# A change to a kernel

A Trainium2 kernel in raw Bass. Each change is traced through the code before it is run; then its result is given, and at the end why.

## The inputs

From the reference program:

~~~python
D_MODEL = 1024
BATCH = 1
SEQ = 256
DEPTH = 2
HEAD_DIM = 64
HEADS_PER_GROUP = 8
DILATION_GROUPS = ((128, 1), (512, 4), (2048, 16))
N_GROUPS = len(DILATION_GROUPS)
ATTN_WIDTH = N_GROUPS * HEADS_PER_GROUP * HEAD_DIM
ATTN_OUT_WIDTH = HEADS_PER_GROUP * HEAD_DIM
CONV_CH = D_MODEL
CONV_WIDTH = 31
D_FF = ((8 * D_MODEL // 3 + 255) // 256) * 256
IN_WIDTH = 3 * ATTN_WIDTH + 2 * CONV_CH + 2 * D_MODEL
ROPE_THETA = 10000.0
Q_BLOCK = 128
EPS = 1e-6
NEG = -1e30
MIX_WIDTH = D_MODEL
FOURIER_WIDTH = MIX_WIDTH // 2
N_HEADS = (MIX_WIDTH - FOURIER_WIDTH) // HEAD_DIM
N_KV_HEADS = 2
KV_GROUP = N_HEADS // N_KV_HEADS
WINDOW = 128
BLOCK = 128
D_FF_2 = 2816
CONV_WIDTH_2 = 3
Q_COLS = N_HEADS * HEAD_DIM
KV_COLS = N_KV_HEADS * HEAD_DIM
IN_COLS = FOURIER_WIDTH + Q_COLS + 2 * KV_COLS
_drawn_inputs = setup_inputs
def setup_inputs(seed=0):
    out = dict(first_inputs(seed))
    for name, value in second_inputs(seed + 1).items():
        if name != "x":
            out[name + "_2"] = value
    return out
def setup_inputs(seed=0):
    import zlib
    import numpy as np
    out = dict(_drawn_inputs(seed))
    spreads = {}
    factors = {'ffn1_norm': 3.976,
     'mix_norm': 4.738,
     'q_norm': 8.0,
     'k_norm': 8.0,
     'conv_ln_g': 3.813,
     'conv_ln_b': 3.227,
     'ffn2_norm': 4.735,
     'norm1_2': 3.7,
     'b_fourier_2': 3.787,
     'q_norm_2': 8.0,
     'k_norm_2': 8.0,
     'sink_2': 8.0,
     'g_fourier_out_2': 6.17,
     'g_attn_out_2': 5.374,
     'norm2_2': 5.554,
     'conv_b_2': 5.508}
    for name, (base, spread) in spreads.items():
        noise = np.random.default_rng([zlib.crc32(name.encode()), seed]).standard_normal(out[name].shape)
        drawn = base * np.exp(spread * noise) if base else spread * noise
        out[name] = __import__('jax').numpy.asarray(drawn.astype(out[name].dtype))
    for name, factor in factors.items():
        out[name] = (out[name] * factor).astype(out[name].dtype)
    return out
~~~

## The kernel

This version passes the check below. Parts that the changes do not touch are left out, as marked.

~~~python
import math
import numpy as np
import concourse.bass as bass
from concourse import mybir
F32 = mybir.dt.float32
F32R = mybir.dt.float32r
ALU = mybir.AluOpType
ACT = mybir.ActivationFunctionType
AX = mybir.AxisListType
P = 128
D = 1024
S = 256
KT = D // P
L = 2
DFF = 2816
JT = DFF // P
# ... lines 17 to 20 left out
TAPS = 31
HALF = TAPS // 2
EPS = 1e-6
NEG = -1e30
TAPS_GLU, TAPS_QK, TAPS_V, TAPS_HEAD = 7, 6, 8, 16
SLOTS = 3
# ... lines 27 to 40 left out
FFN2_0 = WOUT0 + 8
# ... lines 42 to 52 left out
P1 = {}
P2 = {}
def _columns(table, spec):
    at = 0
    for name, n in spec:
        table[name] = at
        at += n
    return at
NP1 = _columns(P1, [("ffn1", 8), ("mix", 8), ("ffn2", 8), ("final", 8), ("glu_b", 16), ("qk_b", 24),
                    ("gate_b", 16), ("qk_g", 6), ("conv_w", 8 * TAPS), ("conv_b", 8), ("ln_g", 8),
                    ("ln_b", 8), ("proj_b", 8)])
NP2 = _columns(P2, [("norm1", 8), ("q_g", 1), ("k_g", 1), ("sink", 8), ("four_b", 4), ("four_g", 4),
# ... lines 65 to 71 stand in the diff
GATE_BANKS = (2, 7)
# ... lines 73 to 85 left out
ADDED = tuple(range(QK0, QK0 + 12)) + tuple(range(GATE0, GATE0 + 6))
ADDED_IN = tuple(sum(c % SLOTS == s for c in ADDED) for s in range(SLOTS))
# ... lines 88 to 91 left out
class Count:
# ... lines 93 to 96 left out
    def at(self, name, ahead=0):
        v = self.n.get(name, 0) + ahead
        for reg, per in self.loops:
            if per.get(name, 0):
                v = reg * per[name] + v
        return v
    def up(self, name, k=1):
        self.n[name] = self.n.get(name, 0) + k
        self.followed.add(name)
        return self.at(name)
    def enter(self, reg, per):
        self.loops.append((reg, per))
        before = dict(self.n), self.followed
# ... lines 110 to 112 left out
        before = dict(self.n), self.followed
# ... lines 114 to 118 left out
    def leave(self, before, times):
        _, per = self.loops.pop()
        before, outer = before
# ... lines 122 to 127 left out
_FFN_LOOP = dict(hi=3, lo=3, pe=3, slot=3, load0=16, load1=16, load2=16, half=1, up=2, silu=2, prod=2,
                 hidhi=2, hid=2)
PER_FFN1 = dict(_FFN_LOOP)
# ... lines 131 to 134 left out
def _ffns(n):
    return dict(half=n * (PAIRS - 1), up=n * JT, silu=n * JT, prod=n * JT, hidhi=n * JT, hid=n * JT,
# ... lines 137 to 147 stand in the diff
    o=4, yc=4, asq=4, asum=1, astat=1, astd=1, uhi=2, uh=2, dft=1, ghi=4, g=4, seq=1, fhi=2, f=2, yf=2, fsum=1, fstat=1,
    fstd=1, mf=4, mixhi=4, mixh=4, wo=1, tap0=JT, conv3=JT, link=1 + 2 * 2 + 3 + 1 + 8 + 1 + 2 + 1 + 2 + 1 + 1 + JT)
class Semaphores:
    NAMES = ("const", "prmld", "gains", "xld0", "xld1", "xld2", "xld3", "load0a", "hi0a", "lo0a", "bv", "mask1", "mask2",
             "spread2", "hi", "lo", "pe", "x", "sq", "stat", "std", "h32", "hhi", "h", "prm", "silu", "prod", "hidhi", "hid",
             "half", "sig", "u", "z", "zg", "turn0", "turn1", "turn2", "zsq", "qstat", "qvar", "qstd", "qrstd", "qbc", "bg", "rot",
# ... lines 154 to 160 stand in the diff
    state = {"at": -(-nc.sbuf_base // 64) * 64}
    def sb(name, shape, dt, at=None):
        size = int(np.prod(shape[1:])) * 4
        if at is None:
            at = state["at"]
            state["at"] += -(-size // 64) * 64
        return nc.alloc_sbuf_tensor_at(name, shape, dt, offset=at)
# ... lines 168 to 172 left out
    h_lo = sb("h_lo", [P, KT, S], F32R)
# ... lines 174 to 179 stand in the diff
    prm_all = sb("prm_all", [P, L * (NP1 + NP2)], F32)
    prm = sb("prm", [P, max(NP1, NP2)], F32)
    qk_bg = sb("qk_bg", [P, 4 * QK_CHUNKS], F32)
    gate_hb = sb("gate_hb", [P, 16], F32)
    std = sb("std", [P, 2, S], F32)
    rstd = sb("rstd", [P, 2, S], F32)
    small = sb("small", [P, 96], F32)
    at_a = state["at"]
# ... lines 188 to 190 left out
    at_v = state["at"]
    v_sb = sb("v", [P, 2, GROUPS * 512], F32)
    hid_hi = sb("hid_hi", [P, 2, S], F32R, at_v)
    hid_lo = sb("hid_lo", [P, 2, S], F32R, at_v + 2048)
    silu_t = sb("silu_t", [P, 2, S], F32, at_v + 4096)
# ... lines 196 to 201 stand in the diff
    n_lo = sb("n_lo", [P, KT, S], F32R, at_u + KT * S * 4)
# ... lines 203 to 217 left out
    last_hi = sb("last_hi", [P, 2, S], F32R, at_t)
    last_lo = sb("last_lo", [P, 2, S], F32R, at_t + 2048)
    end_hi = sb("end_hi", [P, 2, S], F32R, at_t + 4096)
    end_lo = sb("end_lo", [P, 2, S], F32R, at_t + 6144)
# ... lines 222 to 228 left out
    epsv = sb("epsv", [P, S], F32, at_a + 14336)
    pt2 = sb("pt2", [P, 2, 4, P], F32, at_a + 16384)
    ya = sb("ya", [P, 4, S], F32, at_a + 20480)
# ... lines 232 to 237 stand in the diff
    c3 = sb("c3", [P, 2, 2, S], F32, at_a + 6144)
    g_hi = sb("g_hi", [P, 2, 2, 512], F32R, at_u)
    g_lo = sb("g_lo", [P, 2, 2, 512], F32R, at_u + 8192)
    yf = sb("yf", [P, 4, S], F32, at_u + 16384)
# ... lines 242 to 244 left out
    psum = nc.alloc_psum_tensor("bank", [P, 8, 512], F32)
    bank = [psum[:, i, :] for i in range(8)]
    ident = const[:, C["ident"]:C["ident"] + P]
# ... lines 248 to 254 stand in the diff
        return t.rearrange("p (j s) -> p j s", j=2)
    def natural(t):
        return t.rearrange("p (i e) -> p e i", e=2)
    def evens_first(t):
        return t.rearrange("p (e i) -> p e i", e=2)
    def sp_program(sp):
        cnt = Count({})
        def chunk(c, src, half):
            sp.wait_ge(sem["lo"], cnt.up("lo"))
            w = CW // 2 if half else CW
            sp.dma_start(raw[:, c % SLOTS, 0:w], src[:, 0:w]).then_inc(load[c % SLOTS], 16)
# ... lines 266 to 322 left out
    def pe_program(pe):
        cnt = Count(dict(lo=SLOTS))
        first = {}
        mm = nc.tensor.matmul
        def mm3(out, w_hi, w_lo, a_hi, a_lo, start=False):
# ... lines 328 to 330 left out
        def take(name, k=1):
            pe.wait_ge(sem[name], cnt.up(name, k))
        def tile(part, c, i, n=P):
            return part[:, c % SLOTS, i * P:i * P + n]
        def gates_and_values(t):
# ... lines 336 to 338 left out
            for k in range(KT):
# ... lines 340 to 347 left out
                for j in range(2):
# ... lines 349 to 355 stand in the diff
                take("lo")
            for k in range(nk):
                if by_halves and k == KT // 2:
                    take("lo")
                if added and k == KT // 2:
# ... lines 361 to 382 stand in the diff
            mm(bank[7][:, 0:S], ones, xsq[:, 0, :], start=True, stop=True).then_inc(sem["stat"], 1)
# ... lines 384 to 386 left out
        def down(c, first=False, of_hi=hid_hi, of_lo=hid_lo):
            take("lo")
            for k in range(2):
                take("hid")
# ... lines 391 to 397 stand in the diff
                for k in range(2):
# ... lines 399 to 413 stand in the diff
                pairs(cb + (4 if early else 3), bank[1], 0, KT, n_hi, n_lo, True)
                if not early:
                    down(cb + 4, first)
            pairs(cb, bank[0], 0, KT, n_hi, n_lo, True, ready="h", by_halves=by_halves)
            pairs(cb + 1, bank[1], 0, KT, n_hi, n_lo, True, stat_after=4 if by_halves else 2 if early else 3)
            cnt.up("sq", 4)
            times = PAIRS - 3 if early else PAIRS - 4
            two_tiles(True)
            with pe.Fori(0, times) as i:
                before = cnt.enter(i, per)
                two_tiles(False)
                cnt.leave(before, times)
            if early:
                c = cb + FFN_CHUNKS - 4
                take("up")
                pairs(c, bank[0], 0, KT, n_hi, n_lo, True)
# ... lines 430 to 436 stand in the diff
                    take("up")
# ... lines 438 to 444 stand in the diff
                take("z")
# ... lines 446 to 453 left out
            for c in spread_at(i):
                if c == 0:
                    take("qrstd")
                if c >= 2:
                    pe.wait_ge(sem["qk"], first["qk"] + c - 1)
# ... lines 459 to 507 left out
        def value_chunk(j, c, a_hi_all, a_lo_all, ready=None):
            g = j // 2
            take("lo")
            for k in range(4):
# ... lines 512 to 514 left out
                for st in range(2):
                    a_hi, a_lo = (t[:, kt, st * P:(st + 1) * P] for t in (a_hi_all, a_lo_all))
# ... lines 517 to 519 left out
        def both_stats():
            take("ssum")
            mm(bank[7][:, 0:S], ones, xsq[:, 0, :], start=True, stop=True)
            for st in range(2):
                last = mm(bank[6][:, st:st + 1], xsq[:, 0, st * P:(st + 1) * P], ones[:, 0:1], start=True, stop=True)
# ... lines 525 to 533 stand in the diff
                if j == 1:
# ... lines 535 to 585 left out
            for p in range(4):
                if p >= 2:
                    pe.wait_ge(sem["mix"], cnt.at("mix", p - 1))
                for e in range(2):
                    pairs(PROJ0 + 4 + 2 * p + e, bank[4 + p % 2], 4 * e, 4, s_hi, s_lo, e == 0,
# ... lines 591 to 597 stand in the diff
                for k in range(k0, k1):
                    if ready and k % 2 == 0:
# ... lines 600 to 628 left out
            last.then_inc(sem["stat"], 1)
# ... lines 630 to 686 left out
        def attention(h, quarter):
# ... lines 688 to 693 left out
            elif quarter == 4:
                values2(h)
# ... lines 696 to 703 stand in the diff
                    take("h")
                last = mm3(bank[0][:, 0:S], tile(hi, B_K, k), tile(lo, B_K, k), n_hi[:, k, :], n_lo[:, k, :], start=(k == 0))
            last.then_inc(sem["pe"], 1)
            def in_q0(quarter):
                if quarter == 2:
                    raw_stats()
# ... lines 710 to 721 stand in the diff
                    last = mm3(bank[0][:, st * P:(st + 1) * P], a_hi, a_lo, tile(hi, B_V, k), tile(lo, B_V, k),
# ... lines 723 to 751 left out
        def dft_part(c, k, st):
            a_hi, a_lo = (t[:, k, st * P:(st + 1) * P] for t in (f_hi, f_lo))
# ... lines 754 to 812 left out
                    mm(bank[4][:, 0:S], ones, ysq[:, 0, :], start=True, stop=True).then_inc(sem["fstat"], 1)
# ... lines 814 to 829 left out
                last.then_inc(sem["wo" if m == 0 else "pe"], 1)
# ... lines 831 to 845 left out
    def act_program(act):
        cnt = Count(dict(pe=SLOTS))
        now = {"x": x, "wide": sq}
        fn = nc.scalar.activation
        def take(name, k=1):
            act.wait_ge(sem[name], cnt.up(name, k))
        def split(c, half=False, added=False):
# ... lines 853 to 857 left out
            if added:
                act.wait_ge(sem["hi"], cnt.at("hi", 1))
                fn(lo[:, s, CW // 2:CW], hi[:, s, CW // 2:CW].bitcast(F32), ACT.Copy, scale=-1.0).then_inc(sem["minus"], 1)
            cnt.up("hi")
# ... lines 862 to 875 stand in the diff
        def scaled_high(p):
            take("h32")
            fn(n_hi[:, 2 * p:2 * p + 2, :], now["wide"][:, 2 * p:2 * p + 2, :], ACT.Copy).then_inc(sem["hhi"], 1)
        def squares(p):
            take("x")
            fn(xsq[:, 2 * p:2 * p + 2, :], now["x"][:, 2 * p:2 * p + 2, :], ACT.Square).then_inc(sem["sq"], 1)
        def projection(c0, half):
            for m in range(KT):
                split(c0 + m + 2, half(c0 + m + 2))
                take("pe")
# ... lines 886 to 895 stand in the diff
            take("up")
# ... lines 897 to 900 left out
        def last_hidden(u):
            take("prod")
            fn(last_hi[:, u, :], prod_t[:, u, :], ACT.Copy).then_inc(sem["hidhi"], 1)
# ... lines 904 to 916 stand in the diff
            with act.Fori(0, PAIRS - 2) as i:
                before = cnt.enter(i, PER_FFN1)
                split(cb + 4)
                silu1(0)
                take("pe")
                split(cb + 5)
                take("half")
                hidden(0)
                take("pe")
                split(cb + 6)
                silu1(1)
                take("pe")
                hidden(1)
                cnt.leave(before, PAIRS - 2)
            c = cb + FFN_CHUNKS - 4
            split(c + 2)
            silu1(0)
            last_hidden(0)
            split(c + 3)
            silu1(1)
            last_hidden(1)
            split(c + 4)
            split(c + 5)
            cnt.up("half")
            cnt.up("pe", 4)
        def qk_step1(i):
            take("pe")
            if i < 2 * QK_CHUNKS:
                src = bank[(QK0 + i) % 3]
                if i >= 3:
                    take("rope")
                for j in range(2):
                    t = qk_tile(i) + j
                    last = fn(zt[:, i % 3, 0, j, :], src[:, j * S:(j + 1) * S], ACT.Identity, scale=col(P1, "qk_g", qk_gain(i)),
                              bias=qk_bg[:, t:t + 1])
# ... lines 952 to 985 left out
        def first_inputs():
            scaled_high(0)
            first_high(0)
            scaled_high(1)
            first_high(1)
            scaled_high(2)
            scaled_high(3)
            act.wait_ge(load[1], 16)
            fn(hi[:, 1, :], raw[:, 1, :], ACT.Copy).then_inc(sem["hi"], 1)
            for p in range(4):
                squares(p)
            take("prm")
        def layer1(l):
# ... lines 999 to 1008 stand in the diff
            take("pe")
            split(VA0 + 3)
            take("pe")
            load_sqrt()
# ... lines 1013 to 1018 stand in the diff
                take("h32")
                fn(h_hi[:, 2 * p:2 * p + 2, :], sq[:, 2 * p:2 * p + 2, :], ACT.Copy).then_inc(sem["hhi"], 1)
# ... lines 1021 to 1090 left out
            def mix_high(p):
                take("mix")
                fn(h_hi[:, 2 * p:2 * p + 2, :], sq[:, 2 * p:2 * p + 2, :], ACT.Copy).then_inc(sem["mixhi"], 1)
# ... lines 1094 to 1096 left out
                split(PROJ0 + 9 + 2 * p, True)
# ... lines 1098 to 1104 stand in the diff
                last = fn(c3[:, u, e, :], ub[:, u, e, 0:S], ACT.Identity, scale=at(4 * e), bias=at(4 * e + 3))
# ... lines 1106 to 1121 left out
                def at(u):
                    return lambda q: prm[:, bass.ds(i * 16 + (P2["conv"] + 16 + 8 * u + q), 1)]
# ... lines 1124 to 1160 left out
        def head_inputs(i):
            take("pe")
            nt, at = (1, 0) if i == 0 else (2, 2 * i - 1)
            src = two(bank[i])[:, 0:nt, :]
# ... lines 1165 to 1169 left out
        def exps2(h):
            for i in range(4):
                take("nm")
                at = 4 * h + i
                src = p2[:, h % 2, i // 2, i % 2, 0:S + 1]
                fn(src, src, ACT.Exp, scale=-1.0, bias=nmx[:, at:at + 1], accum_out=den[:, at:at + 1]).then_inc(sem["p"], 1)
# ... lines 1176 to 1180 left out
        def y_out(h):
            act.wait_ge(sem["o"], cnt.at("o", 1))
            fn(ysq[:, h, :], bank[6][:, 0:S], ACT.Square).then_inc(sem["asq"], 1)
            fn(ya[:, h, :], bank[6][:, 0:S], ACT.Copy).then_inc(sem["yc"], 1)
        def dft_high(st, part):
            src = bank[st] if part == 0 else bank[(2, 7)[st]]
            fn(g_hi[:, st, part, :], src[:, :], ACT.Copy, scale=small[:, 94 + st:95 + st]).then_inc(sem["ghi"], 1)
        def mix_high(tiles, src):
# ... lines 1189 to 1207 stand in the diff
            split(B_DFT0)
# ... lines 1209 to 1255 left out
                last.then_inc(sem["yf"], 1)
            split(B_WO0 + 2)
            take("fstat")
            fn(std[:, 1, :], bank[4][:, 0:S], ACT.Sqrt, scale=1.0 / 512, bias=eps).then_inc(sem["fstd"], 1)
# ... lines 1260 to 1274 left out
        act.dma_start(prm[:, 0:KT], d["prm"][:, P1["ffn1"]:P1["ffn1"] + KT]).then_inc(sem["gains"], 16)
        for p in range(4):
            act.dma_start(x[:, 2 * p:2 * p + 2, :], d["x"][:, 2 * p:2 * p + 2, :]).then_inc(sem[f"xld{p}"], 16)
        act.dma_start(prm_all[:, :], d["prm"]).then_inc(sem["prmld"], 16)
        act.dma_start(const[:, :], d["const"][:, 0:C["mask1"]]).then_inc(sem["const"], 16)
# ... lines 1280 to 1283 left out
        for l in range(L):
# ... lines 1285 to 1294 stand in the diff
        now = {"x": x, "wide": sq}
        start = {}
        roped = {}
        def take(name, k=1):
            v.wait_ge(sem[name], cnt.up(name, k))
        def pe_after(c):
            return start["pe"] + (c + 1)
        def link(ins):
            ins.then_inc(sem["link"], 1)
            v.wait_ge(sem["link"], cnt.up("link"))
# ... lines 1305 to 1311 left out
            return v.tensor_tensor(out, full, high.bitcast(F32), ALU.subtract).then_inc(sem[name], 1)
# ... lines 1313 to 1329 stand in the diff
                return prm_all[:, at:at + 1]
            return col(table, gain, t)
        def scale_x(p, table, gain):
            take("x")
            for j in range(2):
                t = 2 * p + j
                last = v.tensor_scalar(now["wide"][:, t, :], now["x"][:, t, :], gain_of(table, gain, t), None, ALU.mult)
            last.then_inc(sem["h32"], 1)
        def scaled_low(p):
            take("hhi")
            low_part(n_lo[:, 2 * p:2 * p + 2, :], now["wide"][:, 2 * p:2 * p + 2, :], n_hi[:, 2 * p:2 * p + 2, :], "h")
# ... lines 1341 to 1344 left out
            v.tensor_tensor(xsq[:, 0, :], xsq[:, 0, :], xsq[:, 1, :], ALU.add).then_inc(sem["ssum"], 1)
# ... lines 1346 to 1348 left out
        def up(u, c, out):
            v.wait_ge(sem["pe"], c)
            v.tensor_tensor(out, two(bank[u][:, :]), rstd[:, 0, :].unsqueeze(1).broadcast_to([P, 2, S]), ALU.mult)\
                .then_inc(sem["up"], 1)
        def product(u, value_of):
            take("silu")
            v.tensor_tensor(prod_t[:, u, :], silu_t[:, u, :], value_of[:, u, 1, :], ALU.mult).then_inc(sem["prod"], 1)
# ... lines 1356 to 1361 left out
        def end_hidden(u):
            take("hidhi")
            low_part(end_lo[:, u, :], prod_t[:, u, :], end_hi[:, u, :], "hid")
# ... lines 1365 to 1370 stand in the diff
                    take("dpair")
                else:
                    v.wait_ge(sem["pe"], pe_after(c))
                add_to_x(2 + p, p, factor)
        def scaled_residual(c, factor, table, gain):
            for p in range(4):
                if p < 3:
                    take("dpair")
                else:
                    v.wait_ge(sem["pe"], pe_after(c))
                add_to_x(2 + p, p, factor)
                scale_x(p, table, gain)
# ... lines 1383 to 1394 stand in the diff
                if m % 2:
                    v.wait_ge(sem["pe"], pe_after(c0 + m))
# ... lines 1397 to 1400 left out
            v.wait_ge(sem["pe"], pe_after(c0 + KT - 1))
            add_to_x(OUT_BANKS[3], 3, factor)
# ... lines 1403 to 1419 stand in the diff
                split(cb + 4)
                up(0, i * 3 + after0, up_t[:, 0, :, :])
                product(0, up_t)
                split(cb + 5)
                hidden(0)
                split(cb + 6)
                up(1, i * 3 + (after0 + 2), up_t[:, 1, :, :])
                product(1, up_t)
                hidden(1)
                cnt.leave(before, PAIRS - 2)
            c = cb + FFN_CHUNKS - 4
            split(c + 2)
            up(0, pe_after(c), up_t[:, 0, :, :])
            product(0, up_t)
            split(c + 3)
            last_hidden(0)
# ... lines 1436 to 1446 stand in the diff
            both = zt[:, i % 3, :, :, :]
# ... lines 1448 to 1451 left out
        def qk_scale(c, late=False):
# ... lines 1453 to 1456 left out
            v.tensor_tensor(t, norm_of, t, ALU.mult).then_inc(sem["qk"], 1)
# ... lines 1458 to 1466 left out
        def conv_taps(u_done):
            for q in range(4):
                v.wait_ge(sem["u"], u_done + (2 * q + 2))
                before = [None, None]
                for k in range(TAPS):
                    for j in range(2):
                        t = 2 * q + j
                        src = upad[:, t, k:k + S]
# ... lines 1475 to 1477 left out
                        else:
                            v.wait_ge(sem["link"], before[j])
                            ins = v.scalar_tensor_tensor(cv[:, t, :], src, w, cv[:, t, :], ALU.mult, ALU.add)
                        if k < TAPS - 1:
                            ins.then_inc(sem["link"], 1)
# ... lines 1483 to 1486 left out
        def add_values(g, c, scale=None):
# ... lines 1488 to 1504 left out
        def first_inputs():
            def arrived(p):
                v.wait_ge(sem[f"xld{p}"], 16)
                v.sem_inc(sem["x"], 1)
                scale_x(p, P1, "ffn1")
            v.wait_ge(sem["gains"], 16)
            arrived(0)
            scaled_low(0)
            arrived(1)
            first_low(0)
            scaled_low(1)
            arrived(2)
            first_low(1)
            scaled_low(2)
            arrived(3)
            scaled_low(3)
            v.wait_ge(sem["hi"], 2)
# ... lines 1522 to 1539 stand in the diff
            take("std")
# ... lines 1541 to 1545 left out
            for p in range(4):
                n32 = sq[:, 2 * p:2 * p + 2, :]
                v.tensor_tensor(n32, n32, rstd[:, 0, :].unsqueeze(1).broadcast_to([P, 2, S]), ALU.mult)\
                    .then_inc(sem["h32"], 1)
# ... lines 1550 to 1651 left out
            for p in range(4):
                v.wait_ge(sem["pe"], pe_after(PROJ0 + 5 + 2 * p))
# ... lines 1654 to 1659 left out
                v.tensor_tensor(sq[:, 2 * p:2 * p + 2, :], t1[:, :, :], t2[:, :, :], ALU.add).then_inc(sem["mix"], 1)
                if p < 3:
                    split(PROJ0 + 8 + 2 * p, True)
                mix_low(p)
# ... lines 1664 to 1672 stand in the diff
                last = v.scalar_tensor_tensor(c3[:, u, e, :], ub[:, u, e, 1:S + 1], at(4 * e + 1), c3[:, u, e, :],
# ... lines 1674 to 1696 left out
                def at(u):
                    return lambda q: prm[:, bass.ds(i * 16 + (P2["conv"] + 16 + 8 * u + q), 1)]
# ... lines 1699 to 1779 left out
        def dft_low(st, part):
            take("ghi")
            src = bank[st] if part == 0 else bank[(2, 7)[st]]
# ... lines 1783 to 1787 left out
        def mix_half(i, src, gain, tiles):
            link(v.reciprocal(rstd[:, i, :], std[:, i, :]))
            for b in range(2):
                for t in (2 * b, 2 * b + 1):
                    last = v.scalar_tensor_tensor(src[:, t, :], src[:, t, :], col(P2, gain, t), rstd[:, i, :], ALU.mult, ALU.mult)
                last.then_inc(sem["mf"], 1)
# ... lines 1794 to 1800 left out
        def layer2(l):
            start["pe"] = cnt.at("pe")
            roped["rope"] = cnt.at("rope")
            v.tensor_copy(prm[:, 0:NP2], prm_all[:, L * NP1 + l * NP2:L * NP1 + (l + 1) * NP2]).then_inc(sem["prm"], 1)
            take("prm")
# ... lines 1806 to 1814 stand in the diff
            head_var(0)
# ... lines 1816 to 1820 left out
            v.wait_ge(sem["pe"], pe_after(B_V))
            for st in range(2):
                last = v.tensor_scalar(v2[:, st, :], bank[0][:, st * P:(st + 1) * P], small[:, 94 + st:95 + st], None, ALU.mult)
# ... lines 1824 to 1829 stand in the diff
            normed2(0, 0)
# ... lines 1831 to 1846 left out
            dft_low(0, 0)
# ... lines 1848 to 1853 stand in the diff
            normed2(3, 1)
# ... lines 1855 to 1862 left out
            v.tensor_tensor(ysq[:, 0, :], ysq[:, 0, :], ysq[:, 3, :], ALU.add).then_inc(sem["asum"], 1)
# ... lines 1864 to 1873 left out
            mix_half(1, yf, "four_g", 0)
# ... lines 1875 to 1880 stand in the diff
            pair_done(1)
            split(B_FFN0)
            scaled_low(1)
            v.wait_ge(sem["pe"], pe_after(B_WO0 + 3))
            pair_done(2)
            v.wait_ge(sem["pe"], pe_after(B_WO0 + 4))
# ... lines 1887 to 1890 left out
            now["layer"] = l + 1
# ... lines 1892 to 1903 stand in the diff
            cnt.end(before, PER_LAYER2)
    def pool_program(pool):
        cnt = Count({})
        for l in range(L):
            layer = cnt.begin()
            for c in ADDED:
                pool.wait_ge(sem["minus"], cnt.up("minus"))
                pool.dma_start(lo[:, c % SLOTS, CW // 2:CW], d["w1"][l * CHUNKS1 + c][:, CW // 2:CW], accum_op=ALU.add)\
                    .then_inc(sem[f"added{c % SLOTS}"], 16)
            cnt.end(layer, dict(minus=len(ADDED)))
    with nc.Block() as block:
        @block.sync
        def _(sp):
            sp_program(sp)
            sp.wait_ge(sem["x"], 4 + L * (PER_LAYER1["x"] + PER_LAYER2["x"]))
# ... lines 1919 to 1921 left out
        def _(pe):
            pe_program(pe)
        @block.scalar
        def _(act):
            act_program(act)
        @block.vector
        def _(v):
            dve_program(v)
        @block.gpsimd
        def _(pool):
# ... lines 1932 to 1937 left out
def _pair_chunks(w, tile_pairs, k0=0, nk=None):
    t = _tiles(w, w.shape[0] // P, w.shape[1] // P)
    nk = nk or t.shape[0]
# ... lines 1941 to 1955 left out
def _constants():
# ... lines 1957 to 1973 left out
    for qt in range(2):
# ... lines 1975 to 1979 left out
        at = C["mask1"] + qt * 2 * S
        c[:, at:at + 2 * S] = np.where(np.concatenate(valid, axis=1), 0, NEG)
# ... lines 1982 to 1988 stand in the diff
    half = np.zeros((HD, ROWS * HD), np.float32)
# ... lines 1990 to 1995 left out
def _layout(i):
    w1, bv, prm = [], [], []
# ... lines 1998 to 2022 left out
        gains = np.concatenate([np.tile(i["q_norm"][l], (1, 2)), np.tile(i["k_norm"][l], (1, 2))]).T
# ... lines 2024 to 2042 left out
        wo = i["w_o_2"][l]
# ... lines 2044 to 2050 left out
        cw, cb = i["conv_w_2"][l], i["conv_b_2"][l]
# ... lines 2052 to 2070 left out
~~~

## The check

Each version is built for the chip and then run in the instruction-level simulator with its race detector on. The run must end, and the outputs must be finite and agree with the reference within bounds. A version can fail by a data race, a semaphore race, a deadlock, NaN or inf, wrong values, a read of memory that it has not written, or a refusal by the build. The simulator fills memory that was never written with NaN and refuses most reads of bytes that still belong to an earlier tile.

## Change 1, to the kernel above

~~~diff
--- before.py
+++ after.py
@@ -65,7 +65,7 @@
                     ("attn_g", 4), ("norm2", 8), ("conv", JT * 8)])
 C = {}
 NCONST = _columns(C, [("ident", P), ("ones", P), ("heads", P), ("rot", P), ("cos1", S), ("sin1", S),
-                      ("cos2", S), ("sin2", S), ("eps", 1),
+                      ("cos2", S), ("sin2", S), ("eps", 1), ("eps2", 1),
                       ("sums", 2 * HD - 2), ("mask1", 4 * S), ("mask2", 2 * S)])
 V_BANKS = ((0, 1), (2, 3), (0, 1))
 PROJ_BANKS = (0, 2, 3, 7)
@@ -137,11 +137,11 @@
                 dpair=3 * n)
 PER_LAYER1 = dict(
     _stream(CHUNKS1), **_ffns(2), minus=len(ADDED), added0=16 * ADDED_IN[0], added1=16 * ADDED_IN[1],
-    added2=16 * ADDED_IN[2], x=16, sq=16, stat=4, std=4, h32=16, hhi=16, h=16, prm=1,
+    added2=16 * ADDED_IN[2], x=12, sq=12, stat=3, std=3, h32=16, hhi=16, h=16, prm=1,
     bv=32, sig=8, u=8, z=12, qstat=12, qstd=2, qrstd=2, qbc=12, zg=12, turn0=4 * 64, turn1=4 * 64, turn2=4 * 64, rope=12, qk=12, bg=1, v=3, gate=8,
     s=16, nm=16, p=16, rd=8, pn=16, pt=16, ptc=16, o=8, yc=4, ythi=2, yth=2,
     conv=8, mu=1, cc=8, csq=4, cvar=1, cstd=1, cn=4, cs=4, cshi=4, csh=4, mix=4, mixhi=4, mixh=4,
-    ssum=3, link=2 * 3 + 1 + 2 * 2 + KT * (TAPS - 1) + 12 + 2 + 4)
+    ssum=3, link=2 * 3 + 2 * 2 + KT * (TAPS - 1) + 12 + 2 + 4)
 PER_LAYER2 = dict(
     _stream(CHUNKS2), **_ffns(1), x=8, sq=8, ssum=2, stat=2, std=2, h32=8, hhi=8, h=8, prm=1,
     z=3, zsq=3, qstat=2, qvar=2, qstd=2, qrstd=2, rot=3, rope=3, qbc=3, qk=3, v=1, s=4, nm=16, p=16, pn=8, pt=8, ptc=8,
@@ -154,7 +154,7 @@
              "rope", "qk", "v", "gate", "s", "nm", "p", "pt", "ptc", "o", "ythi", "yth", "conv", "mu", "cc", "csq", "cvar",
              "cstd", "cn", "cs", "cshi", "csh", "mix", "mixhi", "mixh", "link", "out", "up", "tap0", "dpair", "conv3",
              "uhi", "uh", "dft", "ghi", "g", "seq", "fhi", "f", "ssum", "rd", "pn", "yc", "asq", "asum", "astat", "astd",
-             "yf", "fsum", "fstat", "fstd", "mf", "wo", "minus", "added0", "added1", "added2")
+             "yf", "fsum", "fstat", "fstd", "mf", "wo", "fgain", "psq", "plink", "psum", "pstat", "pstd", "minus", "added0", "added1", "added2")
 def build(nc, d):
     sem = {n: nc.alloc_semaphore("s_" + n) for n in Semaphores.NAMES}
     load = [nc.alloc_semaphore(f"s_load{i}") for i in range(SLOTS)]
@@ -174,6 +174,7 @@
     sq = sb("sq", [P, KT, S], F32)
     const = sb("const", [P, C["mask1"]], F32)
     eps = const[:, C["eps"]:C["eps"] + 1]
+    eps2 = const[:, C["eps2"]:C["eps2"] + 1]
     at_m = state["at"]
     mask_f = sb("mask_f", [P, 2, 2 * S], F32)
     mask2 = sb("mask2", [P, 2, S], F32, at_m)
@@ -196,6 +197,7 @@
     prod_t = sb("prod_t", [P, 2, S], F32, at_v + 6144)
     up_t = sb("up_t", [P, 2, 2, S], F32, at_v + 8192)
     xsq = sb("xsq", [P, KT, S], F32, at_a + 16384)
+    psq = sb("psq", [P, KT, S], F32, at_a)
     at_u = state["at"]
     upad = sb("upad", [P, KT, UPW], F32)
     n_hi = sb("n_hi", [P, KT, S], F32R, at_u)
@@ -232,6 +234,7 @@
     zz = sb("zz", [P, 5, S], F32, at_v)
     r1 = sb("r1", [P, 2, S], F32, at_v + 5120)
     r2 = sb("r2", [P, 2, S], F32, at_v + 7168)
+    fin = sb("fin", [P, 2, S], F32, at_v + 9216)
     p2 = sb("p2", [P, 2, 2, 2, S + 4], F32, at_t + 2048)
     zsq2 = sb("zsq2", [P, 2, S], F32, at_t)
     ub = sb("ub", [P, 2, 2, S + 2], F32, at_a)
@@ -248,7 +251,7 @@
     ones = const[:, C["ones"]:C["ones"] + P]
     heads = const[:, C["heads"]:C["heads"] + P]
     rot = const[:, C["rot"]:C["rot"] + P]
-    nmx, den, rden, _, nsink = (small[:, 16 * i:16 * i + 16] for i in range(5))
+    nmx, den, rden, fgain, nsink = (small[:, 16 * i:16 * i + 16] for i in range(5))
     def col(table, name, i=0):
         return prm[:, table[name] + i:table[name] + i + 1]
     def two(t):
@@ -349,7 +352,8 @@
                     last = mm3(out[:, j * S:(j + 1) * S], tile(hi, c, 2 * k + j), tile(lo, c, 2 * k + j),
                                h_hi[:, k, :], h_lo[:, k, :], start=(k == 0 and j == 0))
             last.then_inc(sem["pe"], 1)
-        def pairs(c, out, k0, nk, a_hi, a_lo, start, ready=None, stat_after=None, by_halves=False, added=False):
+        def pairs(c, out, k0, nk, a_hi, a_lo, start, ready=None, stat_after=None, by_halves=False, added=False,
+                  final_after=None):
             if by_halves:
                 pe.wait_ge(sem["lo0a"], 1)
             else:
@@ -361,22 +365,17 @@
                     take(f"added{c % SLOTS}", 16)
                 if k == stat_after:
                     summed_stat()
+                if k == final_after:
+                    final_stat(bank[6][:, 0:S], 1)
                 if ready and k % 2 == 0:
                     take(ready)
                 for j in range(2):
                     last = mm3(out[:, j * S:(j + 1) * S], tile(hi, c, 2 * k + j), tile(lo, c, 2 * k + j),
                                a_hi[:, k0 + k, :], a_lo[:, k0 + k, :], start=start and k == 0 and j == 0)
             last.then_inc(sem["pe"], 1)
-        def stat_pair(p, squares):
-            take("sq")
-            for j in range(2):
-                last = mm(bank[7][:, 0:S], ones, squares[:, 2 * p + j, :], start=(p + j == 0),
-                          stop=(p == 3 and j == 1), skip_group_check=True)
-            if p == 3:
-                last.then_inc(sem["stat"], 1)
-        def spare_products(n):
-            for _ in range(n):
-                mm(bank[6][:, 0:S], ones, const[:, C["cos1"]:C["cos1"] + S], start=True, stop=True)
+        def final_stat(out, seam):
+            pe.wait_ge(sem["psum"], seam)
+            mm(out, ones, psq[:, 0, :], start=True, stop=True).then_inc(sem["pstat"], 1)
         def summed_stat():
             take("ssum")
             pe.wait_ge(sem["const"], 16)
@@ -391,7 +390,7 @@
                 for m in range(KT):
                     last = down_tile(c, k, m, of_hi, of_lo, start=first and k == 0 and m % 2 == 0)
                 last.then_inc(sem["half" if k == 0 else "pe"], 1)
-        def last_down(c, norm_follows, of_hi, of_lo):
+        def last_down(c, of_hi, of_lo):
             take("lo")
             take("hid", 2)
             for m in range(KT):
@@ -399,15 +398,10 @@
                     last = down_tile(c, k, m, of_hi, of_lo)
                 if m % 2:
                     last.then_inc(sem["dpair" if m < KT - 1 else "pe"], 1)
-                    if norm_follows and m >= 5:
-                        stat_pair((m - 5) // 2, sq)
-            if norm_follows:
-                stat_pair(2, sq)
-                stat_pair(3, sq)
-        def ffn(cb, per, early, norm_follows=False, by_halves=False):
+        def ffn(cb, per, early, by_halves=False, carried=False):
             def two_tiles(first):
                 take("up")
-                pairs(cb + 2, bank[0], 0, KT, n_hi, n_lo, True)
+                pairs(cb + 2, bank[0], 0, KT, n_hi, n_lo, True, final_after=4 if first and carried else None)
                 if early:
                     down(cb + 3, first)
                 take("up")
@@ -430,7 +424,7 @@
                 take("up")
                 pairs(c + 1, bank[1], 0, KT, n_hi, n_lo, True)
                 down(c + 2)
-                last_down(c + 3, norm_follows, last_hi, last_lo)
+                last_down(c + 3, last_hi, last_lo)
             else:
                 c = cb + FFN_CHUNKS - 7
                 for j in range(4):
@@ -438,7 +432,7 @@
                     pairs(c + j, bank[j % 2], 0, KT, n_hi, n_lo, True)
                 down(c + 4)
                 down(c + 5, False, last_hi, last_lo)
-                last_down(c + 6, norm_follows, end_hi, end_lo)
+                last_down(c + 6, end_hi, end_lo)
             cnt.up("up", 2)
         def qk_tail1(i):
             if 1 <= i <= 2 * QK_CHUNKS:
@@ -525,9 +519,7 @@
             last.then_inc(sem["stat"], 1)
         def layer1(l):
             first["qk"] = cnt.at("qk")
-            if l:
-                spare_products(15)
-            ffn(0, PER_FFN1, True, by_halves=l == 0)
+            ffn(0, PER_FFN1, True, by_halves=l == 0, carried=l > 0)
             cnt.up("sq", 4)
             for j in range(4):
                 value_chunk(j, VA0 + j, n_hi, n_lo, "h" if j < 2 else None)
@@ -591,7 +583,7 @@
                           ready="csh" if p == 0 else None)
             cnt.up("mix", 4)
             project(WOUT0)
-            ffn(FFN2_0, PER_FFN1, True, norm_follows=True)
+            ffn(FFN2_0, PER_FFN1, True)
         def project(c0):
             def part(m, k0, k1, ready=False):
                 c = c0 + m
@@ -696,8 +688,6 @@
         def layer2(l):
             first["qk"] = cnt.at("qk")
             first["rope"] = cnt.at("rope")
-            if l == 0:
-                spare_products(10)
             take("lo")
             for k in range(KT):
                 if k % 2 == 0:
@@ -710,12 +700,16 @@
                     head_stats(0)
                     turned(0)
             def in_q1(quarter):
+                if quarter == 1 and l == 0:
+                    final_stat(bank[0][:, S:2 * S], 2)
                 if quarter == 2:
                     head_stats(1)
                     turned(1)
             chunk_quarters(B_Q0, bank[1], in_q0)
             chunk_quarters(B_Q0 + 1, bank[2], in_q1)
             take("lo")
+            if l == 0:
+                pe.wait_ge(sem["pstd"], 2)
             for k in range(KT):
                 for st in range(2):
                     a_hi, a_lo = (t[:, k, st * P:(st + 1) * P] for t in (n_hi, n_lo))
@@ -862,14 +856,27 @@
         def load_sqrt():
             act.wait_ge(sem["const"], 16)
             fn(small[:, 90:91], eps, ACT.Sqrt)
-        def final_norm():
-            load_sqrt()
-            for p in range(4):
-                take("x")
-                fn(sq[:, 2 * p:2 * p + 2, :], x[:, 2 * p:2 * p + 2, :], ACT.Square).then_inc(sem["sq"], 1)
-            act.wait_ge(sem["const"], 16)
-            take("stat")
-            fn(std[:, 0, :], bank[7][:, 0:S], ACT.Sqrt, scale=1.0 / D, bias=eps).then_inc(sem["std"], 1)
+        def final_gains():
+            for l in range(L):
+                gains = slice(l * NP1 + P1["final"], l * NP1 + P1["final"] + KT)
+                fn(fgain[:, l * KT:(l + 1) * KT], prm_all[:, gains], ACT.Square).then_inc(sem["fgain"], 1)
+            act.wait_ge(sem["fgain"], L)
+            fn(fgain, fgain, ACT.Sqrt, bias=eps).then_inc(sem["fgain"], 1)
+        def fused_input(p, l):
+            scaled_high(p)
+            take("x")
+            if l == 0 and p == 0:
+                act.wait_ge(sem["fgain"], L + 1)
+            for t in (2 * p, 2 * p + 1):
+                out, src = xsq[:, t, :], x[:, t, :]
+                if l == L - 1:
+                    out, src = natural(out), evens_first(src)
+                last = fn(out, src, ACT.Square, scale=fgain[:, l * KT + t:l * KT + t + 1])
+            last.then_inc(sem["sq"], 1)
+            fn(psq[:, 2 * p:2 * p + 2, :], x[:, 2 * p:2 * p + 2, :], ACT.Square).then_inc(sem["psq"], 1)
+        def final_std(out, src, seam):
+            act.wait_ge(sem["pstat"], seam)
+            fn(out, src, ACT.Sqrt, scale=1.0 / D, bias=eps).then_inc(sem["pstd"], 1)
         def scaled_input(p):
             scaled_high(p)
             squares(p)
@@ -886,10 +893,10 @@
                 if m % 2 == 0 and m:
                     scaled_input(m // 2 - 1)
             scaled_input(3)
-        def scaled_std():
+        def scaled_std(floor=eps):
             load_sqrt()
             take("stat")
-            fn(std[:, 0, :], bank[7][:, 0:S], ACT.Sqrt, scale=1.0 / D, bias=eps).then_inc(sem["std"], 1)
+            fn(std[:, 0, :], bank[7][:, 0:S], ACT.Sqrt, scale=1.0 / D, bias=floor).then_inc(sem["std"], 1)
         def silu(u, gate_of):
             fn(silu_t[:, u, :], gate_of[:, u, 0, :], ACT.Silu).then_inc(sem["silu"], 1)
         def silu1(u):
@@ -904,13 +911,16 @@
         def end_hidden(u):
             take("prod")
             fn(end_hi[:, u, :], prod_t[:, u, :], ACT.Copy).then_inc(sem["hidhi"], 1)
-        def ffn1(cb):
+        def ffn1(cb, carried=False):
             split(cb + 2)
-            scaled_std()
+            scaled_std(eps2 if carried else eps)
             silu1(0)
             take("pe")
             split(cb + 3)
             hidden(0)
+            if carried:
+                load_sqrt()
+                final_std(std[:, 1, :], bank[6][:, 0:S], 1)
             silu1(1)
             take("pe")
             hidden(1)
@@ -999,10 +1009,10 @@
             if l == 0:
                 first_inputs()
             else:
+                for p in range(4):
+                    fused_input(p, l - 1)
                 take("prm")
-                for p in range(4):
-                    scaled_input(p)
-            ffn1(0)
+            ffn1(0, l > 0)
             for p in range(4):
                 scaled_input(p)
             split(VA0 + 2)
@@ -1013,6 +1023,8 @@
             take("stat")
             fn(std[:, 0, :], bank[7][:, 0:S], ACT.Sqrt, scale=1.0 / D, bias=eps)
             fn(small[:, 92:94], bank[6][:, 0:2], ACT.Sqrt, scale=1.0 / D, bias=eps).then_inc(sem["std"], 1)
+            if l == 0:
+                final_gains()
             split(VA0 + 4)
             take("pe")
             for p in range(4):
@@ -1098,7 +1110,6 @@
             mix_high(3)
             projection(WOUT0, half_chunk_1)
             ffn1(FFN2_0)
-            final_norm()
         def tap0(u, at):
             take("up")
             for e in range(2):
@@ -1189,19 +1200,25 @@
             for b in range(2):
                 take("mf")
                 high_part(h_hi[:, tiles + 2 * b:tiles + 2 * b + 2, :], src[:, 2 * b:2 * b + 2, :], "mixhi")
-        def layer2():
+        def layer2(l):
             for p in range(4):
-                scaled_input(p)
+                if l == 0:
+                    fused_input(p, L - 1)
+                else:
+                    scaled_input(p)
+            now["wide"] = x
             split(B_Q0 + 1)
             take("prm")
             head_inputs(0)
             load_sqrt()
             take("stat")
-            fn(small[:, 92:94], bank[4][:, 0:2], ACT.Sqrt, scale=1.0 / D, bias=eps).then_inc(sem["std"], 1)
+            fn(small[:, 92:94], bank[4][:, 0:2], ACT.Sqrt, scale=1.0 / D, bias=eps if l else eps2).then_inc(sem["std"], 1)
             split(B_V, True)
             split(B_U0)
             head_inputs(1)
             head_std(0)
+            if l == 0:
+                final_std(fin[:, 0, :], bank[0][:, S:2 * S], 2)
             split(B_U0 + 1)
             head_inputs(2)
             take("pe")
@@ -1285,10 +1302,11 @@
             before = cnt.begin()
             layer1(l)
             cnt.end(before, PER_LAYER1)
-        now["x"], now["wide"] = sq, x
+        now["x"] = sq
         for l in range(L):
             before = cnt.begin()
-            layer2()
+            now["wide"] = sq if l == 0 else x
+            layer2(l)
             cnt.end(before, PER_LAYER2)
     def dve_program(v):
         cnt = Count(dict(pe=SLOTS))
@@ -1313,17 +1331,36 @@
         def norm_low(p):
             take("hhi")
             low_part(h_lo[:, 2 * p:2 * p + 2, :], sq[:, 2 * p:2 * p + 2, :], h_hi[:, 2 * p:2 * p + 2, :], "h")
-        def final_norm(last_layer):
-            cnt.up("sq", 4)
-            take("std")
-            link(v.reciprocal(rstd[:, 0, :], std[:, 0, :]))
-            for p in range(4):
-                for t in (2 * p, 2 * p + 1):
-                    out, src, scale = x[:, t, :], x[:, t, :], rstd[:, 0, :]
-                    if last_layer:
-                        out, src, scale = natural(sq[:, t, :]), evens_first(src), evens_first(scale)
-                    last = v.scalar_tensor_tensor(out, src, col(P1, "final", t), scale, ALU.mult, ALU.mult)
-                last.then_inc(sem["x"], 1)
+        def final_sum(seam):
+            v.wait_ge(sem["psq"], 4 * seam)
+            for n, w in enumerate((4, 2)):
+                v.tensor_tensor(psq[:, 0:w, :], psq[:, 0:w, :], psq[:, w:2 * w, :], ALU.add).then_inc(sem["plink"], 1)
+                v.wait_ge(sem["plink"], 4 * (seam - 1) + n + 1)
+            v.tensor_tensor(psq[:, 0, :], psq[:, 0, :], psq[:, 1, :], ALU.add).then_inc(sem["psum"], 1)
+        def final_rstd(out, src, seam):
+            v.wait_ge(sem["pstd"], seam)
+            v.reciprocal(out, src).then_inc(sem["plink"], 1)
+            v.wait_ge(sem["plink"], 4 * seam - 1)
+        def final_scale(l, rstd_f, tiles):
+            for t in tiles:
+                at = l * NP1 + P1["final"] + t
+                out, part, scale = x[:, t, :], x[:, t, :], rstd_f
+                if l == L - 1:
+                    out, part, scale = natural(sq[:, t, :]), evens_first(part), evens_first(scale)
+                last = v.scalar_tensor_tensor(out, part, prm_all[:, at:at + 1], scale, ALU.mult, ALU.mult)
+            if KT - 1 in tiles:
+                last.then_inc(sem["plink"], 1)
+        def fused_scale(p, l):
+            take("x")
+            at = l * NP1 + P1["final"]
+            next_at = (l + 1) * NP1 + P1["ffn1"] if l < L - 1 else L * NP1 + P2["norm1"]
+            for t in (2 * p, 2 * p + 1):
+                out, part = sq[:, t, :], x[:, t, :]
+                if l == L - 1:
+                    out, part = natural(out), evens_first(part)
+                last = v.tensor_scalar(out, part, prm_all[:, at + t:at + t + 1], prm_all[:, next_at + t:next_at + t + 1],
+                                       ALU.mult, ALU.mult)
+            last.then_inc(sem["h32"], 1)
         def gain_of(table, gain, t):
             if table is P2 and gain == "norm1":
                 at = L * NP1 + now["layer"] * NP2 + P2["norm1"] + t
@@ -1365,6 +1402,17 @@
         def add_to_x(b, p, factor):
             part = now["x"][:, 2 * p:2 * p + 2, :]
             v.scalar_tensor_tensor(part, two(bank[b][:, :]), factor, part, ALU.mult, ALU.add).then_inc(sem["x"], 1)
+        def fused_residual(c, factor, l):
+            for p in range(4):
+                if p < 3:
+                    take("dpair")
+                else:
+                    v.wait_ge(sem["pe"], pe_after(c))
+                add_to_x(2 + p, p, factor)
+                fused_scale(p, l)
+                if p:
+                    scaled_low(p - 1)
+            scaled_low(3)
         def residual(c, factor):
             for p in range(4):
                 if p < 3:
@@ -1383,12 +1431,6 @@
                 if p:
                     scaled_low(p - 1)
             scaled_low(3)
-        def prepare(table, gain):
-            for p in range(4):
-                scale_x(p, table, gain)
-                if p:
-                    scaled_low(p - 1)
-            scaled_low(3)
         def projection(c0, half, factor, table, gain):
             for m in range(KT - 1):
                 split(c0 + m + 2, half(c0 + m + 2))
@@ -1403,17 +1445,21 @@
             scale_x(3, table, gain)
             split(c0 + KT + 1, half(c0 + KT + 1))
             scaled_low(3)
-        def ffn1(cb, gain=None):
+        def ffn1(cb, l, gain=None, carried=False):
             summed_squares()
             split(cb + 2)
             scaled_rstd()
             up(0, pe_after(cb), up_t[:, 0, :, :])
+            if carried:
+                final_sum(1)
             product(0, up_t)
             split(cb + 3)
             hidden(0)
             up(1, pe_after(cb + 1), up_t[:, 1, :, :])
             product(1, up_t)
             hidden(1)
+            if carried:
+                final_rstd(rstd[:, 1, :], std[:, 1, :], 1)
             with v.Fori(0, PAIRS - 2) as i:
                 after0 = pe_after(cb + 2)
                 before = cnt.enter(i, PER_FFN1)
@@ -1436,11 +1482,15 @@
             up(1, pe_after(c + 1), up_t[:, 1, :, :])
             product(1, up_t)
             last_hidden(1)
+            if carried:
+                final_scale(l - 1, rstd[:, 1, :], range(KT))
             split(c + 4)
+            if carried:
+                v.wait_ge(sem["plink"], 4)
             if gain:
                 scaled_residual(c + 3, 0.5, P1, gain)
             else:
-                residual(c + 3, 0.5)
+                fused_residual(c + 3, 0.5, l)
             split(c + 5)
         def rope1(i, turns):
             take(f"turn{i % 3}", 64)
@@ -1522,18 +1572,16 @@
             v.tensor_tensor(lo[:, 1, :], raw[:, 1, :], hi[:, 1, :].bitcast(F32), ALU.subtract).then_inc(sem["lo"], 1)
             v.wait_ge(sem["prmld"], 16)
             v.tensor_copy(prm[:, 0:NP1], prm_all[:, 0:NP1]).then_inc(sem["prm"], 1)
-            take("prm")
+            v.wait_ge(sem["prm"], 1)
         def layer1(l):
             start["pe"] = cnt.at("pe")
-            if l == 0:
-                first_inputs()
-            else:
-                v.wait_ge(sem["x"], cnt.at("x", 4))
+            if l:
                 v.tensor_copy(prm[:, 0:NP1], prm_all[:, l * NP1:(l + 1) * NP1]).then_inc(sem["prm"], 1)
                 take("prm")
-                prepare(P1, "ffn1")
+            else:
+                cnt.up("prm")
             roped["rope"] = cnt.at("rope")
-            ffn1(0, "mix")
+            ffn1(0, l, "mix", carried=l > 0)
             summed_squares()
             split(VA0 + 2)
             split(VA0 + 3)
@@ -1664,9 +1712,7 @@
                 if p < 3:
                     split(PROJ0 + 9 + 2 * p, True)
             projection(WOUT0, half_chunk_1, 0.5, P1, "ffn2")
-            ffn1(FFN2_0)
-            cnt.up("x", 4)
-            final_norm(l == L - 1)
+            ffn1(FFN2_0, l)
         def conv3(u, at):
             take("tap0")
             for e in range(2):
@@ -1806,9 +1852,11 @@
             link(v.tensor_scalar(nsink[:, 0:HEADS], prm[:, P2["sink"]:P2["sink"] + HEADS], -1.0, None, ALU.mult))
             summed_squares()
             split(B_Q0 + 1)
+            if l == 0:
+                final_sum(2)
             rope2(0)
             take("std")
-            v.tensor_scalar(epsv[:, :], bank[3][:, 0:S], EPS / D, EPS * EPS, ALU.mult, ALU.add)
+            v.tensor_scalar(epsv[:, :], bank[3][:, 0:S], EPS / D, EPS * EPS if l else EPS * EPS * EPS, ALU.mult, ALU.add)
             link(v.reciprocal(small[:, 94:96], small[:, 92:94]))
             split(B_V, True)
             split(B_U0)
@@ -1824,6 +1872,8 @@
             last.then_inc(sem["v"], 1)
             head_var(1)
             if l == 0:
+                final_rstd(fin[:, 1, :], fin[:, 0, :], 2)
+                final_scale(L - 1, fin[:, 1, :], range(2))
                 v.wait_ge(sem["mask2"], 16)
             scaled_min2(0)
             rope2(2)
@@ -1848,6 +1898,8 @@
             dft_low(1, 0)
             split(B_WF)
             scaled_min2(3)
+            if l == 0:
+                final_scale(L - 1, fin[:, 1, :], range(2, KT))
             dft_low(0, 1)
             dft_low(1, 1)
             normed2(3, 0)
@@ -1875,6 +1927,8 @@
             split(B_WO0 + 3, True)
             split(B_WO0 + 4, True)
             take("wo")
+            if l == 0:
+                v.wait_ge(sem["plink"], 8)
             pair_done(0)
             scaled_low(0)
             v.wait_ge(sem["pe"], pe_after(B_WO0 + 2))
@@ -1892,12 +1946,12 @@
             ffn2(B_FFN0)
         v.sem_inc(sem["lo"], SLOTS)
         cnt.up("hi", 2)
+        first_inputs()
         for l in range(L):
             before = cnt.begin()
             layer1(l)
             cnt.end(before, PER_LAYER1)
         now["x"], now["wide"], now["layer"] = sq, x, 0
-        prepare(P2, "norm1")
         for l in range(L):
             before = cnt.begin()
             layer2(l)
@@ -1982,7 +2036,7 @@
         q = (qt * P + i)[:, None]
         at = C["mask2"] + qt * S
         c[:, at:at + S] = np.where(np.abs(q - np.arange(S)[None, :]) <= 128, 0, NEG)
-    c[:, C["eps"]] = EPS
+    c[:, C["eps"]], c[:, C["eps2"]] = EPS, EPS * EPS
     c[:, C["sums"] + HD - 2:C["sums"] + HD] = (i[:, None] // HD == np.arange(2)[None, :])
     return c
 def _spread():
~~~

### Trace

1. The hunks in order.
 - A constant column `eps2`.
 - `PER_LAYER1`: `x`, `sq` 16→12, `stat`, `std` 4→3, one `link` fewer.
 - Semaphores `fgain`, `psq`, `plink`, `psum`, `pstat`, `pstd`.
 - Buffers: `psq` at `at_a` (8 KiB), `fin` at `at_v + 9216` (2 KiB), `fgain` = `small[:, 48:64]`.
 - PE: `pairs(final_after=...)`, `final_stat` into bank 6 or into bank 0 columns S:2S. `stat_pair` and `spare_products` go, and V waits `pstd`.
 - ACT: `final_gains`, `fused_input`, `final_std` and the `eps2` floors.
 - DVE: `final_sum`, `final_rstd`, `final_scale`, `fused_scale`, `fused_residual`. `prepare` goes, and `first_inputs` moves ahead of the loop.
 - Host: column `eps2` = EPS².

2. Space. `const` held 4·128 + 4·256 + 1 + 126 = 1663 columns, 6652 bytes, padded to 6656. With `eps2` it is 6656 exactly, so nothing after it moves. `fin` ends at `at_v` + 11264; `v_sb` there has 2·GROUPS·512·4 bytes, 12288 with three groups. `zz`, `r1`, `r2` end at 5120, 7168, 9216, so `fin` begins just past them.

3. Arithmetic. The old path was y = x·r·gf, then y·gn normalised. The new one is x·gf·gn over sqrt(mean((x·gf)²) + EPS²). The exact floor is EPS·(mean x² + EPS); dropping EPS·mean x² costs about 1e-6 relative for gains near one. `final` is not in the scaled factors. `fgain` = sqrt(g² + eps) is |g| to the same order, and only its square enters. `epsv` takes EPS³, which is EPS times the new floor. The last layer's `natural(out)`, `evens_first(src)` pair is used in `fused_input`, `fused_scale` and `final_scale` alike. These agree.

4. Does the `x` count still meet its waits? Initial 4, then three sets of 4 adds per layer: 28 after two layers. DVE takes 4 in `first_inputs`, then 4 for mix, 4 in `projection`, 4 in `fused_scale` per layer: 4 + 24 = 28. ACT takes 12 per layer, so layer 2's `fused_input` takes 25..28. SP's last wait is 4 + L·(12 + 8), consistent.

5. `h32`: DVE makes 4 before `begin`, then 16 per layer (mix, norm, ffn2, fused), 36 by the start of layer 2. ACT takes 16 per layer and then 33..36. `h` and `hhi` follow the same pattern. `sq`: ACT raises 12 per layer, and PE counts 4 + 4 + 4. `stat` and `std` lose only the final norm's one. `prm`: `first_inputs` waits for a literal 1, layer 0 does `cnt.up("prm")`, layer 1 takes 2. The counts match.

6. `plink` is raised by DVE alone. Seam 1: two adds give 1, 2 (waits `4*0+n+1`), reciprocal 3 (waits `4*1-1`), `final_scale` 4. Seam 2: 5, 6, 7; `range(2)` raises nothing because KT-1 is absent, `range(2, KT)` raises 8. The waits for 4 and 8 match.

7. Seam 1 for deadlock. PE in `pairs(cb + 2)` at k = 4 waits `psum` 1. DVE reaches `final_sum(1)` straight after `up(0, ...)`, which already released that chunk, and needs only `psq` ≥ 4, raised by ACT before its `ffn1`. ACT reaches `final_std` after `hidden(0)`, needing `product(0)`, which DVE issues after `final_sum`. DVE then waits in `product(1)` for `silu1(1)`, behind `final_std`, whose `pstat` comes from PE's k = 4. `final_rstd` comes later still. No cycle. Bank 6 is outside banks 2..5 of the down products and bank 7 of the statistic.

8. Seam 1 data. `x` is rewritten in place by `final_scale(0, ...)` at the end of the first FFN. Its other reader, ACT's Square, finished before `psq` 4. In the carried FFN `scaled_residual` adds to `x` only after `v.wait_ge(sem["plink"], 4)`. `rstd[:, 1, :]` is held through the FFN, whose `up` reads slot 0 only.

9. Overwriting `prm` for l = 1: the old wait on `x` is gone. Can ACT still read layer 0's columns? DVE's last `scaled_low(3)` waits `hhi` from ACT's `fused_input(3, 0)`, which follows ACT's layer-0 work, and ACT reads `prm_all` there. Ordered.

10. Seam 2: bank 0 holds the K product in 0:S, read by `head_inputs(0)` on ACT, while `final_stat` writes S:2S of the same bank. The Trainium skill's PSUM page makes a same-bank, same-quadrant overlap of two engines a collision even at disjoint columns. PE reaches the write in quarter 1 of `B_Q0 + 1`, after `head_stats(0)` and `turned(0)` of the previous chunk's quarter 2. These consume what `head_inputs(0)` produces; their waits are in left-out lines. In addition ACT raises `z`/`zsq` after reading that bank, so the order appears present. The `start` clears flags, not data, and K is complete by then.

11. The following V product also uses bank 0. PE has `pe.wait_ge(sem["pstd"], 2)` before it, raised by ACT's read itself. Cycle? ACT's `final_std` follows `head_std(0)`, fed by DVE's `head_var(0)`, which precedes DVE's wait on `pe_after(B_V)`. `final_sum(2)` needs only `psq` 8. PE's quarter 1 therefore runs. Closed.

12. `psq` at `at_a` in layer 2: `rope2(0)` follows `final_sum(2)` on DVE; does it or ACT write bytes at `at_a` before PE reads `psq[:, 0, :]`? The layer-2 buffers of that region are partly left out. The printed ones differ: `zz`, `r1`, `r2` in `at_v`, `epsv` at +14336, `pt2` and `xsq` at +16384, `ya` at +20480; `ub`, `c3` belong to the later FFN. No printed line collides.

13. Sources for the late scaling: `x` stays intact until `pair_done` scales into it, behind `plink` 8. `sq` is overwritten only after `scaled_low(3)` read it. `fin` is written by ACT, read after `pstd` 2.

14. `fgain` is written in layer 0 by `final_gains`, after `prm` ordered `prm_all`; the Sqrt waits for both Squares, and `fused_input` waits L + 1 = 3. Columns 48:64 were the unnamed slice. All new operands are SBUF or PSUM on ACT or DVE, and matmul writes PSUM.

15. Weighing. The riskiest access is `final_stat` into bank 0; toward K's reader it leans on the head statistics' waits, and toward V it is closed by `pe.wait_ge(sem["pstd"], 2)`. Next is `psq` at `at_a`, with some neighbours unseen. Every count and chain traced closes, so the forecast is a pass.

Verdict before the run: it passes the check (chance of passing: 79 in 100).

### Result

The version passed the check. It also gave the right result on a Trainium2 chip.

## Why change 1 passed

A near version failed with a data race:

~~~text
RaceCondition: Single-core race (core 0)
READ(x_52) without proper synchronization with prior op WRITE(x_52) which is DVE instruction #837, but this READ is only synchronized with DVE instructions through #836.
Prior Instruction I-14744 : DVE TensorScalarPtr out=[dt.float32@x_52_set:[[2048, 128], [1, 256]]] in=[dt.float32@x_52_set:[[2048, 128], [1, 256]], dt.float32@prm_all_59_set+24:[[1176, 128], [1, 1]], dt.float32@rstd_64_set+256:[[512, 128], [1, 256]]] op0=AluOpType.mult reverse0=False op1=AluOpType.mult reverse1=False apply_transpose=False is_tensor_scalar_addr=False is_scalar_tensor_tensor=True is_tensor_tensor_scan=False negate_second_output=False 
[cut]
~~~

From that version to this one:

~~~diff
--- before.py
+++ after.py
@@ -1336,10 +1336,10 @@
             for n, w in enumerate((4, 2)):
                 v.tensor_tensor(psq[:, 0:w, :], psq[:, 0:w, :], psq[:, w:2 * w, :], ALU.add).then_inc(sem["plink"], 1)
-                v.wait_ge(sem["plink"], 3 * (seam - 1) + n + 1)
+                v.wait_ge(sem["plink"], 4 * (seam - 1) + n + 1)
             v.tensor_tensor(psq[:, 0, :], psq[:, 0, :], psq[:, 1, :], ALU.add).then_inc(sem["psum"], 1)
         def final_rstd(out, src, seam):
             v.wait_ge(sem["pstd"], seam)
             v.reciprocal(out, src).then_inc(sem["plink"], 1)
-            v.wait_ge(sem["plink"], 3 * seam)
+            v.wait_ge(sem["plink"], 4 * seam - 1)
         def final_scale(l, rstd_f, tiles):
             for t in tiles:
@@ -1348,5 +1348,7 @@
                 if l == L - 1:
                     out, part, scale = natural(sq[:, t, :]), evens_first(part), evens_first(scale)
-                v.scalar_tensor_tensor(out, part, prm_all[:, at:at + 1], scale, ALU.mult, ALU.mult)
+                last = v.scalar_tensor_tensor(out, part, prm_all[:, at:at + 1], scale, ALU.mult, ALU.mult)
+            if KT - 1 in tiles:
+                last.then_inc(sem["plink"], 1)
         def fused_scale(p, l):
             take("x")
@@ -1484,4 +1486,6 @@
                 final_scale(l - 1, rstd[:, 1, :], range(KT))
             split(c + 4)
+            if carried:
+                v.wait_ge(sem["plink"], 4)
             if gain:
                 scaled_residual(c + 3, 0.5, P1, gain)
@@ -1924,4 +1928,6 @@
             split(B_WO0 + 4, True)
             take("wo")
+            if l == 0:
+                v.wait_ge(sem["plink"], 8)
             pair_done(0)
             scaled_low(0)
~~~

The easiest break was a DVE-to-DVE dependence through `x`. In the carried FFN, `final_scale(l - 1, rstd[:, 1, :], range(KT))` rewrites `x` in place, and `scaled_residual` then reads it in `add_to_x`, on the same engine. In the near version no wait on that write stood between them: `final_scale` incremented nothing.

The message's prior write, DVE #837, matches that call's first tile. `x_52_set` has no offset, so t = 0. `prm_all_59_set+24` is `P1["final"]` (8+8+8) at l = 0. `rstd_64_set+256` is slot 1. The reader is cut off; likely it is the first `add_to_x`.

The passing version adds `last.then_inc(sem["plink"], 1)` on the call containing tile 7 and `v.wait_ge(sem["plink"], 4)` before the residual. That increment makes four per seam, hence `4 * (seam - 1) + n + 1` and `4 * seam - 1`. `v.wait_ge(sem["plink"], 8)` is the twin ahead of `pair_done(0)`.

The rule is in the message (a read must be synchronised with the prior write). The VectorE page holds it within one engine too: program order there does not make a read-after-write safe. The near version on a chip: not run.

The trace in hindsight. Step 8 decided it, quoting `plink` 4; step 6 counted 4 and 8 rightly.

Step 3 is false: "dropping EPS·mean x²". `fgain` squared is g² + EPS, so mean((x·fgain)²) + EPS² already contains EPS·mean x², and with it the whole exact floor.

Step 9 is false: "ACT reads `prm_all` there". `fused_input` scales by `fgain`; ACT reads `prm_all` in `final_gains`.

Step 8's "Its other reader, ACT's Square" is false: ACT squares `x` twice, and DVE's `fused_scale` reads it too, all issued earlier.

Step 13's "`fin` is written by ACT" holds for slot 0 only: `final_rstd` writes slot 1 on DVE, and `final_scale` reads that slot behind `plink` 7.

Steps 10, 12 and 13 leaned on left-out lines (the waits of `head_stats` and `turned`, neighbours at `at_a`, the body of `pair_done`). The pass settles these for the simulator; the chip gave the right result.

To carry over. When a DVE pass that rewrites a tensor in place is moved ahead of another DVE instruction reading it, check for an increment on its last write or on a later DVE compute instruction and a wait for it before that reader, or an explicit drain between them, and recount every threshold on the semaphore used.
